# A change to a kernel

A Trainium2 kernel in Tile. Each change is traced through the code before it is run; then its result is given, and at the end why.

## The inputs

From the reference program:

~~~python
D_MODEL = 2048
BATCH = 1
SEQ = 256
DEPTH = 1
HEAD_DIM = 128
H_A = 4
H_B = 6
H_C = 6
N_HEADS = H_A + H_B + H_C
H_SOFT = H_B + H_C
MIX_WIDTH = N_HEADS * HEAD_DIM
N_BRANCH = 3
D_FF = -(-(8 * D_MODEL) // (3 * 256)) * 256
Q_BLOCK = 128
MOBA_BLOCK = 256
MOBA_TOPK = 3
MOBA_Q_CHUNK = 32
DILATIONS = ((128, 1), (512, 4), (2048, 16))
BAND_BLOCK = 128
N_BUCKETS = 32
MAX_DISTANCE = 2048
RMS_EPS = 1e-6
NEG_INF = -1e30
kernel_name = 'hybrid_sb_moba_dilated_block'
_drawn_inputs = setup_inputs
def setup_inputs(seed: int = 0) -> dict:
    key = jax.random.key(seed)
    ks = jax.random.split(key, 11)
    def nrm(k, shape, s):
        return jax.random.normal(k, shape, jnp.float32) * s
    return {
        'x': nrm(ks[0], (BATCH, SEQ, D_MODEL), 1.0),
        'g_mix': 1.0 + nrm(ks[1], (DEPTH, D_MODEL), 0.02),
        'w_in': nrm(ks[2], (DEPTH, D_MODEL, 3 * MIX_WIDTH + N_BRANCH * D_MODEL), D_MODEL ** -0.5),
        'q_gain': 1.0 + nrm(ks[3], (DEPTH, H_SOFT, HEAD_DIM), 0.02),
        'k_gain': 1.0 + nrm(ks[4], (DEPTH, H_SOFT, HEAD_DIM), 0.02),
        'w_branch': nrm(ks[5], (DEPTH, MIX_WIDTH, D_MODEL), (MIX_WIDTH / N_BRANCH) ** -0.5),
        'w_out': nrm(ks[6], (DEPTH, D_MODEL, D_MODEL), D_MODEL ** -0.5),
        'g_ffn': 1.0 + nrm(ks[7], (DEPTH, D_MODEL), 0.02),
        'w_gu': nrm(ks[8], (DEPTH, D_MODEL, 2 * D_FF), D_MODEL ** -0.5),
        'w_down': nrm(ks[9], (DEPTH, D_FF, D_MODEL), D_FF ** -0.5),
        'rel_bias': nrm(ks[10], (N_BUCKETS, H_SOFT), 0.5),
    }
def setup_inputs(seed=0):
    import zlib
    import numpy as np
    out = dict(_drawn_inputs(seed))
    spreads = {}
    factors = {'g_mix': 5.4, 'q_gain': 8.0, 'k_gain': 8.0, 'g_ffn': 4.011}
    for name, (base, spread) in spreads.items():
        noise = np.random.default_rng([zlib.crc32(name.encode()), seed]).standard_normal(out[name].shape)
        drawn = base * np.exp(spread * noise) if base else spread * noise
        out[name] = __import__('jax').numpy.asarray(drawn.astype(out[name].dtype))
    for name, factor in factors.items():
        out[name] = (out[name] * factor).astype(out[name].dtype)
    return out
~~~

## The kernel

This version passes the check below. Parts that the changes do not touch are left out, as marked.

~~~python
from contextlib import ExitStack
import numpy as np
import concourse.bass as bass
import concourse.tile as tile
from concourse import mybir
from concourse._compat import with_exitstack
F32 = mybir.dt.float32
F32R = mybir.dt.float32r
U16 = mybir.dt.uint16
AF = mybir.ActivationFunctionType
ALU = mybir.AluOpType
AX = mybir.AxisListType
PSUM = bass.MemoryType.PSUM
DRAM = bass.MemoryType.DRAM
P = 128
D = 2048
S = 256
NT = S // P
KT = D // P
HD = 128
H_A, H_B, H_C = 4, 6, 6
NH = H_A + H_B + H_C
H_SOFT = H_B + H_C
D_FF = 5632
NF = D_FF // P
NB = 512
EPS = 1e-6
SCALE = HD ** -0.5
N_BUCKETS = 32
MAX_DISTANCE = 2048
NEG = -1e30
NDIST = 3 * P
PAR_AT = (0, KT, 2 * KT, 2 * KT + H_SOFT, 2 * KT + 2 * H_SOFT)
NPAR = PAR_AT[-1]
def distance_tables():
# ... lines 36 to 41 left out
    bucket = np.where(d < exact, np.maximum(d, 0), np.minimum(large, N_BUCKETS - 1))
    onehot = ((bucket[None, :] == np.arange(N_BUCKETS)[:, None]) & (d >= 0)[None, :]).astype(np.float32)
    count = (d <= P).astype(np.int64) + (d % 4 == 0) + (d % 16 == 0)
    causal = np.where(d >= 0, 0.0, NEG)
    dilated = np.where((d >= 0) & (count > 0), np.log(np.maximum(count, 1)), NEG)
    extra = np.concatenate([np.tile(causal, (H_B, 1)), np.tile(dilated, (H_C, 1))])
    return onehot, extra.astype(np.float32)
@with_exitstack
def hybrid_block(ctx: ExitStack, tc: tile.TileContext, x, rel_bias, w_in, w_branch, w_out, w_gu, w_down, xT, gains,
                 onehot, extra, out):
    nc = tc.nc
    x, out = x[0], out[0]
    w_in, w_branch, w_out, w_gu, w_down = (w[0] for w in (w_in, w_branch, w_out, w_gu, w_down))
    consts = ctx.enter_context(tc.tile_pool(name="consts", bufs=1))
    small = ctx.enter_context(tc.tile_pool(name="small", bufs=2))
    acc = ctx.enter_context(tc.tile_pool(name="acc", bufs=2, space=PSUM))
    tr = ctx.enter_context(tc.tile_pool(name="tr", bufs=2, space=PSUM))
    pat = ExitStack()
    att = pat.enter_context(tc.tile_pool(name="att", bufs=1, space=PSUM))
    dram = ctx.enter_context(tc.tile_pool(name="dram", bufs=1, space=DRAM))
    consts.tile([P, 344], F32, name="fill")
    par = consts.tile([P, NPAR], F32, name="par")
    nc.scalar.dma_start(par, gains)
    g1, g2, q_gain, k_gain = (par[:, a:b] for a, b in zip(PAR_AT, PAR_AT[1:]))
    ident = consts.tile([P, P], F32, name="ident")
    nc.gpsimd.memset(ident, 0.0)
    tc.keep_in_program_order(nc.gpsimd.affine_select(out=ident, in_=ident, compare_op=ALU.not_equal, fill=1.0, base=0,
                                                     pattern=[[-1, P]], channel_multiplier=1))
    def pool(stack, name, side, bufs=1):
        return stack.enter_context(tc.tile_pool(name=name, bufs=bufs, side=side, reuse_waits="tile"))
    h2_stack, ph1, pm, pgx = ExitStack(), ExitStack(), ExitStack(), ExitStack()
    LINE = 512
    pool(ctx, "rim", "right").tile([P, (LINE - 32) // 4], F32, name="rim")
    wpool = pool(ctx, "wpool", "right", 5)
    scratch = pool(ctx, "scratch", "right", 12)
    gx = pool(pgx, "gx", "right", 2)
    def half_kb(dt=F32):
        return scratch.tile([P, NB], dt, name="sc")
    turn = ["ps", "qs"]
    def banks():
        turn.reverse()
        return [acc.tile([P, NB], F32, name=turn[1]) for _ in range(2)]
    def fetch(dst, src):
        tc.keep_in_program_order(nc.sync.dma_start(dst, src))
    def split(hi, lo, src, pin=False):
        for op in nc.scalar.copy(hi, src), nc.vector.tensor_sub(lo, src, hi.bitcast(F32)):
            if pin:
                tc.keep_in_program_order(op)
    def raw_weights(w, row0, c, col0):
        raw = wpool.tile([P, 2, NB], F32, name="w_raw", bufs=4)
        src = w[row0 + c * P: row0 + (c + 2) * P, col0: col0 + NB].rearrange("(k p) n -> p k n", p=P)
        return raw, nc.sync.dma_start(raw, src)
    split_count = [0]
    at_split = {}
    def after_split():
        split_count[0] += 1
        for step in at_split.pop(split_count[0], ()):
            step()
    def behind(n, step, *args):
        at_split.setdefault(n, []).append(lambda: step(*args))
    def weights(w, row0, k0, nk, col0):
        for c in range(k0, nk, 2):
            raw = raw_weights(w, row0, c, col0)[0]
            hi = wpool.tile([P, 2, NB], F32R, name="w_hi")
            lo = wpool.tile([P, 2, NB], F32R, name="w_lo")
            split(hi, lo, raw)
            after_split()
            for k in range(2):
                yield c + k, hi[:, k, :], lo[:, k, :]
    stages, slow_stages = [], []
    def advance(queue):
        while queue:
            try:
                next(queue[0])
                return
            except StopIteration:
                queue.pop(0)
    def finish_stages(queue):
        while queue:
            advance(queue)
    def project(acts, k0, w, row0, nk, col0, ps=None, done=0, upto=None):
        ps = ps or banks()
        for k, w_hi, w_lo in weights(w, row0, done, upto or nk, col0):
            if k:
                advance(stages)
            if k % 2 == 0 and k:
                advance(slow_stages)
            for t in range(NT):
                product(ps[t], *acts.plain(t, k0 + k), w_hi, w_lo, k == 0, k == nk - 1)
        return ps
    def by_turns(ps, w):
        return ps.rearrange("p (j l) -> p j l", l=2), w.rearrange("p (l j) -> p j l", l=2)
    def product(ps, ah, al, wh, wl, start=False, stop=False):
        how = dict(skip_group_check=True)
        (ps, wh), (_, wl) = by_turns(ps, wh), by_turns(ps, wl)
        nc.tensor.matmul(ps, ah, wh, start=start, stop=False, **how)
        nc.tensor.matmul(ps, ah, wl, start=False, stop=False, **how)
        nc.tensor.matmul(ps, al, wh, start=False, stop=stop, **how)
    def rsqrt_mean(dst, ss, n, cols, engine=nc.vector):
        v = small.tile([P, cols], F32, name=f"rs_v{cols}")
        engine.tensor_scalar(v, ss, 1.0 / n, EPS, op0=ALU.mult, op1=ALU.add)
        y = small.tile([P, cols], F32, name=f"rs_y{cols}")
        nc.scalar.activation(y, v, AF.Ln)
        nc.scalar.activation(y, y, AF.Exp, scale=-0.5)
        t = small.tile([P, cols], F32, name=f"rs_t{cols}")
        for it in range(2):
            engine.tensor_mul(t, y, y)
            engine.tensor_mul(t, t, v)
            engine.tensor_scalar(t, t, -0.5, 1.5, op0=ALU.mult, op1=ALU.add)
            engine.tensor_mul(dst if it else y, y, t)
    def transpose4(src):
        pt = tr.tile([P, 4, P], F32, name="tr")
        for i in range(4):
            nc.tensor.transpose(pt[:, i, :], src[:, i * P:(i + 1) * P], ident)
        return pt
    class Columns:
        def __init__(self, pl, name, nk):
            self.hi, self.lo = (pl.tile([P, nk, S], F32R, name=f"{name}_{n}") for n in ("hi", "lo"))
        def put(self, c, t, src, pin=False):
            k, q = slice(4 * c, 4 * c + 4), slice(t * P, (t + 1) * P)
            split(self.hi[:, k, q], self.lo[:, k, q], src, pin)
        def plain(self, t, k):
            return self.hi[:, k, t * P:(t + 1) * P], self.lo[:, k, t * P:(t + 1) * P]
    def sum_steps(t0, t1):
        a11, a12, a21, a22 = (a[:, 2 * kh:2 * kh + 2, :] for a in (t0, t1) for kh in range(2))
        yield nc.vector.tensor_sub(a22, a21, a22)
        yield nc.vector.tensor_sub(a21, a11, a21)
        yield nc.vector.tensor_sub(a11, a22, a11)
        yield nc.vector.tensor_add(a12, a12, a11)
    def sums(t0, t1):
        for _ in sum_steps(t0, t1):
            pass
    SUM_AT = {3: (1, 0), 5: (1, 1), 6: (0, 0), 7: (0, 1)}
    class Sums:
        def __init__(self, pl, name, wc, alloc=True):
            self.wc, self.name, self.s = wc, name, {}
            if alloc:
                for c in wc:
                    self.place(pl, c)
        def place(self, pl, c):
            self.s[c] = [pl.tile([P, 4, S], F32R, name=f"{self.name}_s{n}{c}") for n in ("hi", "lo")]
        def put_sums(self, c, t0, t1, whole=None):
            sums(t0, t1)
            if whole is not None:
                split(*self.s[c], whole)
            else:
                for t, a in enumerate((t0, t1)):
                    split(*[x[:, :, t * P:(t + 1) * P] for x in self.s[c]], a)
        def form(self, f, c, j):
            if f in SUM_AT:
                kh, t = SUM_AT[f]
                return [x[:, 2 * kh + j, t * P:(t + 1) * P] for x in self.s[c]]
            return self.plain(*{1: (0, 4 * c + j), 2: (0, 4 * c + 2 + j), 4: (1, 4 * c + 2 + j)}[f])
    class Chunks(Sums):
        def __init__(self, pl, name, n, wc, alloc=True):
            super().__init__(pl, name, wc, False)
            self.t = {}
            if alloc:
                for c in range(n):
                    self.place(pl, c)
        def place(self, pl, c):
            if c in self.wc:
                super().place(pl, c)
                self.t[c] = [[pl.tile(sh, F32R, name=f"{self.name}_{t}{n}{c}") for n in ("hi", "lo")]
                             for t, sh in enumerate(([P, 4, P], [P, 2, P]))]
            else:
                self.t[c] = [pl.tile([P, 4, S], F32R, name=f"{self.name}_{n}{c}") for n in ("hi", "lo")]
        def put(self, c, t, src, pin=False):
            if c in self.wc:
                split(*self.t[c][t], src[:, 2:4] if t else src, pin)
            else:
                split(*[x[:, :, t * P:(t + 1) * P] for x in self.t[c]], src, pin)
        def plain(self, t, k):
            c, i = k // 4, k % 4
            if c in self.wc:
                return [x[:, i - 2 if t else i] for x in self.t[c][t]]
            return [x[:, i, t * P:(t + 1) * P] for x in self.t[c]]
    class Both(Sums):
        def __init__(self, pl, cols, wc):
            super().__init__(pl, "b", wc)
            self.plain = cols.plain
    WC = (0, 1)
    def load(w, k, col0, pl=None, pin=False):
        raw = pl.tile([P, 2, NB], F32, name="g_raw", bufs=6 if pl is gx else 4) if pl else wpool.tile([P, 2, NB], F32, name="w_raw", bufs=4)
        (nc.sync.dma_start if w is w_down and not pin else fetch)(raw, w[k * P:(k + 2) * P, col0:col0 + NB].rearrange("(k p) n -> p k n", p=P))
        return raw
    def parts(src):
        hi = wpool.tile([P, 2, NB], F32R, name="w_hi")
        lo = wpool.tile([P, 2, NB], F32R, name="w_lo")
        split(hi, lo, src)
        advance(stages)
        in_pairs[0] += 1
        if in_pairs[0] % 2:
            advance(slow_stages)
        after_split()
        return hi, lo
    in_pairs = [0]
    def snapshot(ps):
        sb = half_kb()
        nc.scalar.copy(sb, ps)
        return sb
    def add_into(dsts, srcs):
        for d, a in zip(dsts, srcs):
            tc.keep_in_program_order(nc.vector.tensor_add(d, d, a))
    def quarter(acts, w, kh, col0):
        return [load(w, 4 * c + 2 * kh, col0, gx) for c in acts.wc]
    def by_dma(w, colA):
        return w is w_in or (w is w_gu and colA == 0)
    def begin_pair(acts, w, colA, colB, seed=False):
        b11, b12 = (quarter(acts, w, 0, col0) for col0 in (colA, colB))
        p11 = [parts(b) for b in b11]
        u = [gx.tile([P, 2, NB], F32, name="u") for _ in acts.wc]
        for a, b, d in zip(b11, b12, u):
            nc.vector.tensor_add(d, a, b)
        if by_dma(w, colA):
            for c, b in zip(acts.wc, b12):
                rows = w[(4 * c + 2) * P:(4 * c + 4) * P, colB:colB + NB].rearrange("(k p) n -> p k n", p=P)
                tc.keep_in_program_order(nc.gpsimd.dma_start(b, rows, accum_op=ALU.add))
        b21 = quarter(acts, w, 1, colA)
        return p11, b12, u, b21, [parts(b) for b in (u if seed else b21)], seed
    def project_pair(acts, w, colA, colB, begun=None, nxt=None):
        cols = (colA, colB)
        X, Y = banks()
        Z, V = others()
        def form(ps, f, srcs, start, stop, split=False):
            for i, c in enumerate(acts.wc):
                wh, wl = srcs[i] if split else parts(srcs[i])
                for j in range(2):
                    product(ps, *acts.form(f, c, j), wh[:, j], wl[:, j], start and i + j == 0,
                            stop and i + j == len(acts.wc))
        def rest(n, k, p0, p1, start=False, stop=False, raw=None):
            wh, wl = parts(raw or load(w, k, cols[n]))
            for t, ps in ((1, p1), (0, p0)):
                for j in range(2):
                    product(ps, *acts.plain(t, k + j), wh[:, j], wl[:, j], bool(start and t == 1 and j == 0), stop and j == 1)
        ks = [k for c in range(KT // 4) if c not in acts.wc for k in (4 * c, 4 * c + 2)]
        p11, b12, u, b21, second, seed = begun or begin_pair(acts, w, colA, colB)
        form(X, 1, p11, True, True, True)
        if seed:
            nc.scalar.copy(Y, X)
            form(Z, 5, second, True, True, True)
            nc.scalar.copy(V, Z)
            form(Y, 2, b21, False, False)
        else:
            s1 = snapshot(X)
            form(Y, 2, second, True, False, True)
            form(Z, 5, u, True, True)
            z5 = snapshot(Z)
        first = [load(w, k, cols[1]) for k in ks[:2]]
        b22 = quarter(acts, w, 1, colB)
        rest(1, ks[0], Z, V, start=not seed, raw=first[0])
        rest(1, ks[1], Z, V, raw=first[1])
        add_into(u, b22)
        form(X, 6, u, False, True)
        x2 = snapshot(X)
        rest(1, ks[2], Z, V)
        if not by_dma(w, colA):
            add_into(b12, b22)
        form(X, 7, b12, False, True)
        x3 = snapshot(X)
        rest(1, ks[3], Z, V, stop=True)
        if seed:
            nc.vector.tensor_sub(x3, V, x3)
            c22 = x3
        else:
            nc.vector.tensor_sub(z5, z5, x3)
            c22 = half_kb()
            nc.vector.tensor_add(c22, V, z5)
        form(Z, 3, b22, False, True)
        c12 = half_kb()
        nc.vector.tensor_sub(c12, Z, x2)
        for k in ks[:2]:
            rest(0, k, Y, X)
        add_into(u, b21)
        form(X, 4, u, False, False)
        for k in ks[2:]:
            rest(0, k, Y, X, stop=k == ks[-1])
        ahead = begin_pair(*nxt) if nxt else None
        c11 = Y
        if not seed:
            c11 = half_kb()
            nc.vector.tensor_add(c11, Y, s1)
        return (c11, X, c12, c22), ahead
    def idle(n):
        nothing = tr.tile([P, NB], F32, name="tr")
        ones = nc.const_aps.tensor(1.0, [P, NB], mybir.dt.bfloat16)
        for _ in range(n):
            tc.keep_in_program_order(nc.tensor.matmul(nothing, ones[:, :P], ones, start=True, stop=True))
    x1 = dram.tile([NT, P, D], F32, name="x1")
    p1 = pool(ph1, "p1", "left")
    o_raw = p1.tile([P, NH, S], F32, name="o_raw")
    h = Columns(p1, "h", KT)
    hs = Both(p1, h, WC)
    pa = pool(pat, "pa", "left", 2)
    def load_x(c, queue):
        xc = [half_kb() for _ in range(NT)]
        for t in range(NT):
            queue(xc[t], x[t * P:(t + 1) * P, c * NB:(c + 1) * NB])
        return xc
    def squares(xc, dst, c):
        for t in range(NT):
            nc.scalar.activation(half_kb(), xc[t], AF.Square, accum_out=dst[:, t, c:c + 1])
    ss1 = small.tile([P, NT, 4], F32, name="ss1", bufs=1)
    rstd = small.tile([P, NT], F32, name="rstd", bufs=1)
    gq = consts.tile([P, H_SOFT], F32, name="gq")
    V0 = 2 * NH * HD
    G0 = 3 * NH * HD + D + NB
    ONE_BY_ONE, BOTH = 4, 8
    x_raw = o_raw
    def fetch_x(k, n):
        fetch(x_raw[:, k:k + n, :], xT[:, k:k + n, :])
    def pairs_of_rows(k, col):
        return w_in[k * P:(k + 2) * P, col:col + NB].rearrange("(k p) n -> p k n", p=P)
    RAW = {(k, col): wpool.tile([P, 2, NB], F32, name="w_raw", bufs=4) for k in range(0, ONE_BY_ONE, 2) for col in (V0, G0)}
    tc.keep_in_program_order(nc.scalar.preload_act_table_set("natural_log_exp_and_others"))
    for k in range(ONE_BY_ONE):
        for col in (V0, G0):
            if k and col == V0:
                fetch_x(k, 1)
            fetch(RAW[k - k % 2, col][:, k % 2], w_in[k * P:(k + 1) * P, col:col + NB])
            if k == 0 and col == V0:
                fetch_x(k, 1)
    fetch_x(ONE_BY_ONE, BOTH - ONE_BY_ONE)
    idle(8)
    def x_high(k):
        nc.scalar.activation(h.hi[:, k, :], x_raw[:, k, :], AF.Copy, scale=g1[:, k:k + 1])
    def x_low(k):
        return nc.vector.scalar_tensor_tensor(h.lo[:, k, :], x_raw[:, k, :], g1[:, k:k + 1], h.hi[:, k, :].bitcast(F32),
                                       op0=ALU.mult, op1=ALU.subtract)
    first_banks = {V0: banks(), G0: banks()}
    how = dict(skip_group_check=True, stop=False)
    def first_products(col, k, hi, lo):
        for n, w in ((0, hi), (1, hi), (0, lo)):
            for t in range(NT):
                out, cols = by_turns(first_banks[col][t], w[:, k % 2])
                nc.tensor.matmul(out, h.plain(t, k)[n], cols, start=k + n == 0 and w is hi, **how)
    with tc.manual_schedule(engines={mybir.EngineType.PE, mybir.EngineType.DVE, mybir.EngineType.Activation}):
        for k in range(ONE_BY_ONE):
            if k % 2 == 0:
                words = {col: [wpool.tile([P, 2, NB], F32R, name=n) for n in ("w_hi", "w_lo")] for col in (V0, G0)}
            if k:
                x_high(k)
            else:
                nc.vector.tensor_scalar(h.hi[:, 0, :], x_raw[:, 0, :], g1[:, :1], None, op0=ALU.mult)
            for col in (V0, G0):
                raw, (hi, lo) = RAW[k - k % 2, col][:, k % 2], words[col]
                nc.scalar.copy(hi[:, k % 2], raw)
                if col == V0:
# ... lines 390 to 393 left out
    def rest_of_x():
        for k in range(BOTH, KT):
            x_high(k)
            tc.keep_in_program_order(x_low(k))
            if k % 2 == 0:
                rows.append(load_x(len(rows), fetch))
            if k in (12, 13, 15):
                squares(rows[(12, 13, 15).index(k)], ss1, (12, 13, 15).index(k))
            yield
    def first_norm():
        for c in range(3, 4):
            squares(rows[c], ss1, c)
            yield
        sst = small.tile([P, NT], F32, name="sst", bufs=1)
        nc.vector.tensor_reduce(sst, ss1, op=ALU.add, axis=AX.X)
        rsqrt_mean(rstd, sst, D, NT, nc.gpsimd)
        yield
    def sums_of_h():
        chunks = [x_raw[:, 4 * c:4 * c + 4, :] for c in WC]
        def gain(c):
            tc.keep_in_program_order(nc.vector.tensor_mul(chunks[c], chunks[c],
                                                          g1[:, 4 * c:4 * c + 4, None].to_broadcast([P, 4, S])))
            return sum_steps(*(chunks[c][:, :, t * P:(t + 1) * P] for t in range(NT)))
        def put(n):
            split(*hs.s[WC[n]], chunks[n], True)
        for op in gain(0):
            tc.keep_in_program_order(op)
        for _ in range(4):
            yield
        steps = gain(1)
        yield
        put(0)
        yield
        for n, op in enumerate(steps):
            tc.keep_in_program_order(op)
            if n % 2:
                yield
        put(1)
        yield
    rest = [rest_of_x()]
    slow_stages.append(sums_of_h())
    for k in range(ONE_BY_ONE, BOTH, 2):
        for n in range(2):
            x_high(k + n)
            x_low(k + n)
        for col in (V0, G0):
            raw = wpool.tile([P, 2, NB], F32, name="w_raw", bufs=4)
            fetch(raw, pairs_of_rows(k, col))
            hi, lo = (wpool.tile([P, 2, NB], F32R, name=n) for n in ("w_hi", "w_lo"))
            split(hi, lo, raw)
# ... lines 444 to 446 left out
            if k + 2 == BOTH:
                advance(rest)
            if (k, col) != (ONE_BY_ONE, V0):
                advance(slow_stages)
        if k == ONE_BY_ONE:
            for n in (BOTH, BOTH + 4):
                fetch_x(n, 4)
    stages.extend((*rest, first_norm()))
    def keep_before(blk, fill=0.0):
        nc.gpsimd.affine_select(out=blk, in_=blk, compare_op=ALU.is_gt, fill=fill, base=0,
                                pattern=[[0, 2], [1, P]], channel_multiplier=-1)
    signs = half_kb()
    nc.gpsimd.memset(signs[:, :2 * P], -1.0)
    nc.gpsimd.affine_select(out=signs[:, :P], in_=signs[:, :P], compare_op=ALU.is_gt, fill=0.0, base=0,
                            pattern=[[-1, P]], channel_multiplier=1)
    neg = pa.tile([P, 2 * P], F32R, name="neg", bufs=1)
    nc.scalar.copy(neg, signs[:, :2 * P])
    neg_after, neg_ones = neg[:, :P], neg[:, P:]
    vec = dram.tile([H_SOFT, NDIST], F32, name="vec")
    def parameters():
        tc.keep_in_program_order(nc.vector.tensor_mul(gq, q_gain, k_gain))
        tc.keep_in_program_order(nc.vector.tensor_scalar(gq, gq, SCALE, None, op0=ALU.mult))
        yield
        oh_sb, ex_sb, rb_sb = (half_kb() for _ in range(3))
# ... lines 471 to 476 left out
        pb = tr.tile([P, 4 * P], F32, name="tr")
# ... lines 478 to 486 left out
    def backwards(a):
        return a[..., ::-1]
    W0, W1 = 2 * S, 2 * P
    def diag_blocks(a):
        return (a[:, 0:W0].rearrange("p (h q) -> p h q", h=2)[:, :, 0:P],
                a[:, W0:W0 + W1].rearrange("p (h q) -> p h q", h=2))
    def finish(h0, po):
        nc.scalar.copy(o_raw[:, h0:h0 + 2, :], po)
    def stick_breaking(hl, qT, kT, v):
        z = att.tile([P, 2 * NB], F32, name="att")
# ... lines 497 to 502 left out
        l = pa.tile([P, n], F32, name="p", bufs=1)
# ... lines 504 to 506 left out
        sp = pa.tile([P, n], F32, name="pT", bufs=1)
        sp_hi = pa.tile([P, n], F32R, name="sp_hi", bufs=1)
        lo = half_kb(F32R), pa.tile([P, W1], F32R, name="sp_lo", bufs=1)
# ... lines 510 to 522 left out
        c = att.tile([P, 2 * NB], F32, name="att")
# ... lines 524 to 533 left out
        po = tr.tile([P, 2, S], F32, name="tr")
# ... lines 535 to 540 left out
    def softmax_pair(h0, hl, qT, kT, v, bias):
        s = att.tile([P, 2 * NB], F32, name="att")
# ... lines 543 to 548 left out
        p = pa.tile([P, n], F32, name="p", bufs=1)
# ... lines 550 to 553 left out
        st = pa.tile([P, 3, 4], F32, name="sm_st")
# ... lines 555 to 564 left out
        for _ in range(5):
            yield
        pT2 = pa.tile([P, 6 * P], F32, name="pT", bufs=1)
        pTs = [pT2[:, :3 * P], pT2[:, 3 * P:]]
        for i in range(2):
            pt = tr.tile([P, 4 * P], F32, name="tr")
# ... lines 571 to 577 left out
        po = tr.tile([P, 2, S], F32, name="tr")
# ... lines 579 to 582 left out
        finish(h0, po)
    def turn_out(src, room):
        halves = room[:, NB:].bitcast(U16).rearrange("p (b n) -> p b n", b=2)
        tc.keep_in_program_order(nc.scalar.copy(halves, src.bitcast(U16).rearrange("p (n b) -> p b n", b=2)))
        turned = room[:, :NB].bitcast(U16).rearrange("p (k q) -> p k q", k=8)
        tc.keep_in_program_order(nc.scalar.dma_start_transpose(turned, halves.rearrange("p b n -> p (b n)")))
    def turn_in(room):
        words = room[:, NB:]
        turned = room[:, :NB].bitcast(U16).rearrange("p (b k q) -> p b k q", b=2, k=4)
        tc.keep_in_program_order(nc.scalar.copy(words.bitcast(U16).rearrange("p (k q b) -> p b k q", b=2, k=4), turned))
        return words.rearrange("p (k q) -> p k q", k=4)
    joined = []
    def rows_to_columns(g, sbs, dst):
        if g:
            ss = pa.tile([P, 4 * NT * 2], F32, name="ss", bufs=1)
# ... lines 598 to 605 left out
            rr = pa.tile([P, 4 * NT * 2], F32, name="rr", bufs=1)
# ... lines 607 to 624 left out
    def until_joined(g):
        while len(joined) < 4 * (g + 1):
            yield
    def attention(g, qT, kT, v):
        biases = []
        if g:
            for hl in (0, 2):
                bias = pa.tile([P, 2, S], F32, name="bias")
# ... lines 633 to 641 left out
    gate_mem = dram.tile([3, 4, NT, P, NB], F32, name="gate_mem")
    def opened(gt, src, t):
        return nc.scalar.activation(gt, src, AF.Sigmoid, scale=rstd[:, t:t + 1])
    def keep_gate(c, b, srcs):
        for t in reversed(range(NT)):
            gt = kept[c, b][t] if (c, b) in kept else half_kb()
            if (c, b) in unopened:
                nc.scalar.copy(gt, srcs[t])
            else:
                opened(gt, srcs[t], t)
            if (c, b) not in kept:
                nc.gpsimd.dma_start(gate_mem[b, c, t], gt)
    heads = {}
    def keep_v(g, ps):
        heads["v", g] = v = pa.tile([P, NT, NB], F32, name="v")
        def scaled():
            for t in range(NT):
                nc.scalar.activation(v[:, t, :], ps[t], AF.Copy, scale=rstd[:, t:t + 1])
            yield
        if g:
            finish_stages([scaled()])
        else:
            stages.append(scaled())
    def attend(g):
        slow_stages.append(until_joined(g))
        slow_stages.append(attention(g, *heads["qk", g], heads["v", g]))
        slow_stages.append(mark(g))
    done = []
    def mark(g):
        done.append(g)
        return
        yield
    def finish_heads(g):
        while g not in done:
            advance(slow_stages)
    def keep_qk(g, q0, q1, k0, k1):
        sbs = []
        if not g:
            q_scale = small.tile([P, NT], F32, name="sst", bufs=1)
            nc.gpsimd.tensor_scalar(q_scale, rstd, SCALE, None, op0=ALU.mult)
        for t, (src, own) in enumerate(((q0, True), (q1, False), (k0, True), (k1, True))):
            sb = src if own else half_kb()
            nc.scalar.activation(sb, src, AF.Copy, scale=(rstd if g or t >= NT else q_scale)[:, t % NT:t % NT + 1])
            sbs.append(sb)
        heads["qk", g] = qkT = [pa.tile([P, 4, S], F32, name=f"{n}T") for n in "qk"]
        if g:
            stages.append(rows_to_columns(g, sbs, qkT))
        else:
            slow_stages.append(rows_to_columns(g, sbs, qkT))
            slow_stages.append(attention(g, *qkT, heads["v", g]))
            slow_stages.append(mark(g))
    chunks = [(c, b) for c in range(4) for b in range(3)]
    chunks = chunks[4:] + chunks[:4]
    unopened = chunks[:2]
    rooms = [o_raw[:, k:k + 4, :].rearrange("p k q -> p (k q)") for k in range(0, NH, 4)]
    def keep_in(rooms, first, second):
        kept[first], kept[second] = ([room[:, n:n + NB] for room in rooms] for n in (0, NB))
    kept = {}
    keep_in(rooms[:2], (0, 0), (0, 1))
    units = [("v", 0), ("gate", chunks[0]), ("qk", 0), ("qk", 1), ("vv", (1, 2)), ("qk", 2), ("qk", 3),
             ("vg", (3, chunks[1]))]
    units += [("gates", chunks[i:i + 2]) for i in range(2, len(chunks), 2)]
    def gate_col(c, b):
        return 3 * NH * HD + b * D + c * NB
    def pair_of(kind, what):
        if kind == "qk":
            return hs, w_in, what * NB, NH * HD + what * NB
        if kind == "gates":
            return hs, w_in, gate_col(*what[0]), gate_col(*what[1])
        if kind == "vv":
            return hs, w_in, V0 + what[0] * NB, V0 + what[1] * NB
        if kind == "vg":
            return hs, w_in, V0 + what[0] * NB, gate_col(*what[1])
    def in_turn():
        turn.reverse()
        return [acc.tile([P, NB], F32, name=turn[1]) for _ in range(2)]
    def beside():
        return [acc2.tile([P, NB], F32, name=n) for n in "zv"]
    def split_o(k):
        split(o.hi[:, k:k + 4, :], o.lo[:, k:k + 4, :], o_raw[:, k:k + 4, :], True)
    others = in_turn
    ahead = None
    for (kind, what), after in zip(units, units[1:] + [(None, None)]):
        if kind == "gates" and what[0] == chunks[6]:
            finish_stages(slow_stages)
            pat.close()
            acc2 = ctx.enter_context(tc.tile_pool(name="acc2", bufs=1, space=PSUM))
            others = beside
            o = Columns(pool(ph1, "o", "left"), "o", NH)
            turned = pool(ph1, "rooms", "left", NT)
            rooms[2:2] = [turned.tile([P, 2 * NB], F32, name="room") for _ in range(NT)]
            keep_in(rooms[2:4], (1, 0), (0, 2))
            for i in range(NH // 8):
                at_split[split_count[0] + 10 * i + 8] = [lambda k=4 * i: split_o(k)]
        nxt = pair_of(*after)
        if kind in ("qk", "gates", "vv", "vg"):
            ps, ahead = project_pair(*pair_of(kind, what), ahead, nxt)
            if others is in_turn:
                turn.reverse()
        else:
            ps = project(h, 0, w_in, 0, KT, V0 + what * NB if kind == "v" else gate_col(*what),
                         *((first_banks[V0 if kind == "v" else G0], BOTH) if what in (0, chunks[0]) else ()))
            ahead = begin_pair(*nxt) if nxt else None
        if kind != "v":
            finish_stages(stages)
        if kind == "v":
            keep_v(what, ps)
        elif kind == "vv":
            finish_heads(0)
            for i, g in enumerate(what):
                keep_v(g, ps[NT * i:NT * (i + 1)])
            attend(1)
        elif kind == "vg":
            finish_heads(1)
            keep_v(what[0], ps[:NT])
            keep_gate(*what[1], ps[NT:])
            attend(3)
        elif kind == "qk":
            if what == 3:
                finish_heads(1)
            keep_qk(what, *ps)
            if what == 2:
                attend(2)
        elif kind == "gate":
            keep_gate(*what, ps)
        else:
            keep_gate(*what[1], ps[2:])
            keep_gate(*what[0], ps[:2])
    pgx.close()
    m = Columns(pool(pm, "pm", "right"), "m", KT)
    LAST_H = 2
    def to_m(c, srcs, rooms, out_at, in_at):
        n = split_count[0]
        for t in range(NT):
            behind(n + out_at[t], turn_out, srcs[t], rooms[t])
            behind(n + in_at[t], lambda t: m.put(c, t, turn_in(rooms[t]), True), t)
    def take_gate(gt, src):
        gt.append(half_kb())
        fetch(gt[-1], src)
    behind(split_count[0] + 1, split_o, 8)
    behind(split_count[0] + 3, split_o, 12)
    ahead_gates = {}
    for c in range(4):
        turning = [rooms[(NT * c + t) % len(rooms)] for t in range(NT)]
        ms = [room[:, :NB] for room in turning]
        for b, (k0, nk) in enumerate(((0, H_A), (H_A, H_B), (H_A + H_B, H_C))):
            gt = ahead_gates.pop((c, b), None) or list(kept.get((c, b), ()))
            for t in range(NT):
                if (c, b) in unopened:
                    behind(split_count[0] + 1 + t, lambda t, gt: tc.keep_in_program_order(opened(gt[t], gt[t], t)), t, gt)
                elif not gt:
                    behind(split_count[0] + 1 + t, take_gate, gt, gate_mem[b, c, t])
            if (c, b + 1) in unopened:
                ahead_gates[c, b + 1] = []
                for t in range(NT):
                    behind(split_count[0] + 1 + t, take_gate, ahead_gates[c, b + 1], gate_mem[b + 1, c, t])
            ps = project(o, k0, w_branch, k0 * P, nk, c * NB)
            for t in range(NT):
                if b == 0:
                    nc.vector.tensor_mul(ms[t], ps[t], gt[t])
                else:
                    nc.vector.tensor_mul(gt[t], ps[t], gt[t])
                    nc.vector.tensor_add(ms[t], ms[t], gt[t])
        if c == unopened[-1][0]:
            tc.keep_in_program_order(nc.scalar.preload_act_table_set("natural_log_exp_and_others"))
        to_m(c, ms, turning, *(((4, 7), (10, 12)) if c < 3 else ((4, 5), (8, 8))))
    def out_of_rows(src, rooms, pl, name, bufs):
        rooms.append(pl.tile([P, 2, NB], F32, name=name, bufs=bufs).rearrange("p k n -> p (k n)"))
        turn_out(src, rooms[-1])
    def into_h(c, t, rooms):
        words = turn_in(rooms[t])
        nc.vector.tensor_mul(words, words, g2[:, 4 * c:4 * c + 4, None].to_broadcast([P, 4, P]))
        h2.put(c, t, words)
    def next_h(c, xc):
        n, rooms = split_count[0], []
        out_at, in_at = ((4, 8), (11, 14)) if c < 1 else ((4, 7), (9, 11))
        for t in range(NT):
            behind(n + out_at[t], lambda t: out_of_rows(xc[t], rooms, gx, "g_raw", 6), t)
            behind(n + in_at[t], into_h, c, t, rooms)
        if c in WC:
            behind(n + in_at[1] + 1, lambda: h2.put_sums(c, *[r[:, NB:].rearrange("p (k q) -> p k q", k=4) for r in rooms]))
    def next_h_now(c, xc):
        for _ in range(4 - c):
            yield
        for t in range(NT):
            pt = transpose4(xc[t])
            hs = half_kb().rearrange("p (k q) -> p k q", k=4)
            nc.vector.tensor_mul(hs, pt, g2[:, 4 * c:4 * c + 4, None].to_broadcast([P, 4, P]))
            h2.put(c, t, hs)
            yield
    ss2 = small.tile([P, NT, 4], F32, name="ss2", bufs=1)
    def keep_x1(c, ps, xc):
        for t in range(NT):
            nc.vector.tensor_add(xc[t], ps[t], xc[t])
            behind(split_count[0] + (6, 9)[t], lambda t: tc.keep_in_program_order(
                nc.scalar.dma_start(x1[t, :, c * NB:(c + 1) * NB], xc[t])), t)
        squares(xc, ss2, c)
        if c < LAST_H:
            next_h(c, xc)
        else:
            stages.append(next_h_now(c, xc))
    for c in range(4):
        xc = [half_kb() for _ in range(NT)]
        for t in range(NT):
            behind(split_count[0] + (1, 2)[t], lambda t: fetch(xc[t], x[t * P:(t + 1) * P, c * NB:(c + 1) * NB]), t)
        if c == 0:
            ps = project(m, 0, w_out, 0, KT, 0, upto=12)
            second = project(m, 0, w_out, 0, KT, NB, upto=4)
            project(m, 0, w_out, 0, KT, 0, ps, 12)
        elif c == 1:
            ps = project(m, 0, w_out, 0, KT, NB, second, 4)
        else:
            ps = project(m, 0, w_out, 0, KT, c * NB)
        if c == 0:
            ph1.close()
            pe = pool(ctx, "pe", "left")
            WD = (4, 6, 8)
            ORDER = [0, 1, 2, 4, 3, 6, 5, 8, 7, 9, 10]
            EARLY = 3
            a = Chunks(None, "a", NF // 4, WD, False)
            for e in ORDER[:EARLY]:
                a.place(pe, e)
            h2 = Chunks(pool(h2_stack, "h2p", "left"), "h", KT // 4, WC)
            gx = pool(h2_stack, "gx2", "left", 2)
        if c == 3:
            ahead = begin_pair(h2, w_gu, 0, D_FF)
        keep_x1(c, ps, xc)
    pm.close()
    pr = pool(ctx, "pr", "right")
    gd = pool(ctx, "gd", "right", 4)
    rstd2 = small.tile([P, NT], F32, name="rstd2", bufs=1)
    def second_norm():
        sst2 = small.tile([P, NT], F32, name="sst2", bufs=1)
        nc.vector.tensor_reduce(sst2, ss2, op=ALU.add, axis=AX.X)
        rsqrt_mean(rstd2, sst2, D, NT, nc.gpsimd)
        for _ in range(8):
            yield
        tc.keep_in_program_order(nc.scalar.preload_act_table_set("silu_and_others"))
        yield
    stages.append(second_norm())
    a_mem = dram.tile([NF // 4, P, 4, S], F32, name="a_mem")
    PAIR = 22
    def into_a(c, t, rooms):
        words = turn_in(rooms[t])
        if c < EARLY:
            behind(split_count[0] + (7, 10)[t], a.put, c, t, words, True)
        else:
            tc.keep_in_program_order(nc.scalar.dma_start(a_mem[c, :, :, t * P:(t + 1) * P], words))
    def to_a(c, srcs, out_at, in_at, room):
        n, rooms = split_count[0], []
        for t in range(NT):
            behind(n + out_at[t], lambda t: out_of_rows(srcs[t], rooms, *room(t)), t)
            behind(n + in_at[t], into_a, c, t, rooms)
    for c in range(D_FF // NB):
        nxt = (h2, w_gu, (c + 1) * NB, D_FF + (c + 1) * NB, True) if c + 1 < D_FF // NB else None
        (g0, g1_, u0, u1), ahead = project_pair(h2, w_gu, c * NB, D_FF + c * NB, ahead, nxt)
        sg = [half_kb() for _ in range(NT)]
        for t, (g, u) in enumerate(((g0, u0), (g1_, u1))):
            nc.scalar.activation(sg[t], g, AF.Silu, scale=rstd2[:, t:t + 1])
            nc.vector.scalar_tensor_tensor(sg[t], u, rstd2[:, t:t + 1], sg[t], op0=ALU.mult, op1=ALU.mult)
        if c < 9:
            to_a(c, sg, (14, 18), (PAIR + 3, PAIR + 7), lambda t: (pr, "a_raw", 2))
        elif c == 9:
            to_a(c, sg, (6, 10), (14, 18), lambda t: (gd, "g_raw", 4))
        else:
            behind(split_count[0] + 3, lambda: a.place(pd, c))
            for t in range(NT):
                behind(split_count[0] + 3 + t, lambda t: a.put(c, t, transpose4(sg[t])), t)
    def fetch_a(c):
        raw = pr.tile([P, 2, NB], F32, name="a_raw", bufs=2).rearrange("p k (j q) -> p (k j) q", j=2)
        nc.sync.dma_start(raw, a_mem[c])
        return raw
    def take_a(pl, c, raw):
        a.place(pl, c)
        if c in WD:
            t0, t1 = (raw[:, :, t * P:(t + 1) * P] for t in range(NT))
            a.put(c, 0, t0, True)
            a.put(c, 1, t1, True)
            a.put_sums(c, t0, t1, raw)
        else:
            split(*a.t[c], raw, True)
    h2_stack.close()
    pd = pool(ctx, "pd", "left")
    def take_rest():
        cs = ORDER[EARLY:-1]
        raws = [fetch_a(c) for c in cs[:2]]
        for i, (c, steps) in enumerate(zip(cs, (4, 6, 5, 6, 6, 6, 7, 7))):
            for _ in range(steps):
                yield
            take_a(pd, c, raws.pop(0))
            if i + 2 < len(cs):
                raws.append(fetch_a(cs[i + 2]))
    stages.append(take_rest())
    def more_sums(cs, rooms):
        raws = []
        for c in cs:
            raws.append(pr.tile([P, 2, NB], F32, name="a_raw", bufs=2).rearrange("p k (j q) -> p (k j) q", j=2))
            nc.gpsimd.dma_start(raws[-1], a_mem[c])
        yield
        for c, raw, e in zip(cs, raws, rooms):
            a.s[c] = [pe.tile([P, 4, S], F32R, name=f"a_{n}{e}") for n in ("hi", "lo")]
            a.put_sums(c, *(raw[:, :, t * P:(t + 1) * P] for t in range(NT)), raw)
            yield
    def down_pair(c0, mine, spare, queues, more=(), pace=(6, 1)):
        by_seven = WD + more
        with_sums = more_sums(more, ORDER)
        advance([with_sums])
        own = dict(zip(((0, 0), (1, 0), (0, 1), (1, 1)), mine()))
        begun = set()
        xc = {}
        def take_x1():
            for t in range(NT):
                for n in range(2):
                    xc[t, n] = half_kb()
                    fetch(xc[t, n], x1[t, :, c0 + n * NB:c0 + (n + 1) * NB])
                    yield
        x1_back = take_x1()
        def into(ps, lhs, wh, wl, last=False):
            for j in range(2):
                product(ps, *lhs(j), wh[:, j], wl[:, j], id(ps) not in begun, last and j == 1)
                begun.add(id(ps))
        def rest(c, n, kh, last=False):
            k = 4 * c + 2 * kh
            wh, wl = parts(load(w_down, k, c0 + n * NB))
            for t in range(NT):
                into(own[t, n], lambda j: a.plain(t, k + j), wh, wl, last)
        def form(ps, f, c, src, last=False):
            wh, wl = parts(src)
            into(ps, lambda j: a.form(f, c, j), wh, wl, last)
        def seven(c, f1, f5, f6, f7, last):
            def quarter(kh, n, pin=False):
                return load(w_down, 4 * c + 2 * kh, c0 + n * NB, gd, pin and c0 == 0 and c == by_seven[0])
# ... lines 974 to 977 left out
            u = gd.tile([P, 2, NB], F32, name="u", bufs=1)
# ... lines 979 to 996 left out
        def combine(f1, f5, f6, f7):
            s1 = snapshot(f1)
            nc.vector.tensor_add(xc[0, 0], xc[0, 0], s1)
            nc.vector.tensor_add(s1, f6, s1)
            s3 = half_kb()
# ... lines 1002 to 1010 left out
        def by_sevens():
            f = spare()
            for c in by_seven:
                yield from seven(c, *f, c == by_seven[-1])
            yield from combine(*f)
        sevens = by_sevens()
        plain = [(c, n, kh) for c in ORDER if c not in by_seven for kh in range(2) for n in range(2)]
        for i, at in enumerate(plain[:-4]):
# ... lines 1019 to 1026 left out
        for _ in sevens:
# ... lines 1028 to 1039 left out
    def in_acc():
        return banks() + banks()
    def elsewhere():
        return [acc2.tile([P, NB], F32, name=n) for n in "zv"] + [tr.tile([P, NB], F32, name="tr") for _ in range(2)]
    down_pair(0, in_acc, elsewhere, (nc.scalar, nc.gpsimd))
    down_pair(2 * NB, elsewhere, in_acc, (nc.scalar, nc.sync), (5, 7), (3, 2))
_INS = ["x", "rel_bias"]
_WEIGHTS = ["w_in", "w_branch", "w_out", "w_gu", "w_down"]
def kernel(**inputs):
# ... lines 1049 to 1061 left out
    for name, a in given.items():
        arrays[f"in_{name}"] = a
        args.append(nc.dram_tensor(f"in_{name}", a.shape, mybir.dt.from_np(a.dtype), kind="ExternalInput").ap())
    args.append(nc.dram_tensor("out_0", (1, S, D), F32, kind="ExternalOutput").ap())
# ... lines 1066 to 1070 left out
~~~

## The check

Each version is built for the chip and then run in the instruction-level simulator with its race detector on. The run must end, and the outputs must be finite and agree with the reference within bounds. A version can fail by a data race, a semaphore race, a deadlock, NaN or inf, wrong values, a read of memory that it has not written, or a refusal by the build. The simulator fills memory that was never written with NaN and refuses most reads of bytes that still belong to an earlier tile. Tile gives a tile its slot at its first write; tiles of one tag take their slots in the order in which the code first writes them, while other ready work may be reordered; a deadlock over slots is found when the kernel is built.

## Change 1, to the kernel above

~~~diff
--- before.py
+++ after.py
@@ -74,6 +74,7 @@
     pool(ctx, "rim", "right").tile([P, (LINE - 32) // 4], F32, name="rim")
     wpool = pool(ctx, "wpool", "right", 5)
     scratch = pool(ctx, "scratch", "right", 12)
+    ph = pool(pgx, "ph", "right")
     gx = pool(pgx, "gx", "right", 2)
     def half_kb(dt=F32):
         return scratch.tile([P, NB], dt, name="sc")
@@ -294,12 +295,15 @@
         add_into(u, b22)
         form(X, 6, u, False, True)
         x2 = snapshot(X)
-        rest(1, ks[2], Z, V)
+        middle = ks[2:1 + len(ks) // 2]
+        for k in middle:
+            rest(1, k, Z, V)
         if not by_dma(w, colA):
             add_into(b12, b22)
         form(X, 7, b12, False, True)
         x3 = snapshot(X)
-        rest(1, ks[3], Z, V, stop=True)
+        for k in ks[2 + len(middle):]:
+            rest(1, k, Z, V, stop=k == ks[-1])
         if seed:
             nc.vector.tensor_sub(x3, V, x3)
             c22 = x3
@@ -330,8 +334,8 @@
     x1 = dram.tile([NT, P, D], F32, name="x1")
     p1 = pool(ph1, "p1", "left")
     o_raw = p1.tile([P, NH, S], F32, name="o_raw")
-    h = Columns(p1, "h", KT)
-    hs = Both(p1, h, WC)
+    h = Columns(ph, "h", KT)
+    hs = Both(ph, h, WC)
     pa = pool(pat, "pa", "left", 2)
     def load_x(c, queue):
         xc = [half_kb() for _ in range(NT)]
@@ -769,12 +773,20 @@
             keep_gate(*what[0], ps[:2])
     pgx.close()
     m = Columns(pool(pm, "pm", "right"), "m", KT)
+    pair_stack = ExitStack()
+    m_sums = Both(pool(pair_stack, "ms", "right"), m, (0,))
+    gx = pool(pair_stack, "gx3", "right", 2)
     LAST_H = 2
+    def into_m(c, t, room, words):
+        words.append(turn_in(room))
+        m.put(c, t, words[-1], True)
     def to_m(c, srcs, rooms, out_at, in_at):
-        n = split_count[0]
+        n, words = split_count[0], []
         for t in range(NT):
             behind(n + out_at[t], turn_out, srcs[t], rooms[t])
-            behind(n + in_at[t], lambda t: m.put(c, t, turn_in(rooms[t]), True), t)
+            behind(n + in_at[t], into_m, c, t, rooms[t], words)
+        if c in m_sums.wc:
+            behind(n + in_at[1] + 1, lambda: m_sums.put_sums(c, *words))
     def take_gate(gt, src):
         gt.append(half_kb())
         fetch(gt[-1], src)
@@ -796,6 +808,8 @@
                 for t in range(NT):
                     behind(split_count[0] + 1 + t, take_gate, ahead_gates[c, b + 1], gate_mem[b + 1, c, t])
             ps = project(o, k0, w_branch, k0 * P, nk, c * NB)
+            if (c, b) == (3, 2):
+                ahead = begin_pair(m_sums, w_out, 0, NB, True)
             for t in range(NT):
                 if b == 0:
                     nc.vector.tensor_mul(ms[t], ps[t], gt[t])
@@ -804,7 +818,7 @@
                     nc.vector.tensor_add(ms[t], ms[t], gt[t])
         if c == unopened[-1][0]:
             tc.keep_in_program_order(nc.scalar.preload_act_table_set("natural_log_exp_and_others"))
-        to_m(c, ms, turning, *(((4, 7), (10, 12)) if c < 3 else ((4, 5), (8, 8))))
+        to_m(c, ms, turning, *(((4, 7), (10, 12)) if c < 3 else ((3, 4), (8, 9))))
     def out_of_rows(src, rooms, pl, name, bufs):
         rooms.append(pl.tile([P, 2, NB], F32, name=name, bufs=bufs).rearrange("p k n -> p (k n)"))
         turn_out(src, rooms[-1])
@@ -814,7 +828,7 @@
         h2.put(c, t, words)
     def next_h(c, xc):
         n, rooms = split_count[0], []
-        out_at, in_at = ((4, 8), (11, 14)) if c < 1 else ((4, 7), (9, 11))
+        out_at, in_at = ((1, 3), (6, 8)) if c < 1 else ((4, 7), (9, 11))
         for t in range(NT):
             behind(n + out_at[t], lambda t: out_of_rows(xc[t], rooms, gx, "g_raw", 6), t)
             behind(n + in_at[t], into_h, c, t, rooms)
@@ -840,29 +854,31 @@
             next_h(c, xc)
         else:
             stages.append(next_h_now(c, xc))
-    for c in range(4):
-        xc = [half_kb() for _ in range(NT)]
-        for t in range(NT):
-            behind(split_count[0] + (1, 2)[t], lambda t: fetch(xc[t], x[t * P:(t + 1) * P, c * NB:(c + 1) * NB]), t)
-        if c == 0:
-            ps = project(m, 0, w_out, 0, KT, 0, upto=12)
-            second = project(m, 0, w_out, 0, KT, NB, upto=4)
-            project(m, 0, w_out, 0, KT, 0, ps, 12)
-        elif c == 1:
-            ps = project(m, 0, w_out, 0, KT, NB, second, 4)
-        else:
-            ps = project(m, 0, w_out, 0, KT, c * NB)
-        if c == 0:
-            ph1.close()
-            pe = pool(ctx, "pe", "left")
-            WD = (4, 6, 8)
-            ORDER = [0, 1, 2, 4, 3, 6, 5, 8, 7, 9, 10]
-            EARLY = 3
-            a = Chunks(None, "a", NF // 4, WD, False)
-            for e in ORDER[:EARLY]:
-                a.place(pe, e)
-            h2 = Chunks(pool(h2_stack, "h2p", "left"), "h", KT // 4, WC)
-            gx = pool(h2_stack, "gx2", "left", 2)
+    def take_x(cs, at):
+        xc = [[half_kb() for _ in range(NT)] for c in cs]
+        for i, c in enumerate(cs):
+            for t in range(NT):
+                behind(split_count[0] + at + NT * i + t,
+                       lambda i, c, t: fetch(xc[i][t], x[t * P:(t + 1) * P, c * NB:(c + 1) * NB]), i, c, t)
+        return xc
+    xc = take_x((0, 1), 6)
+    ps, _ = project_pair(m_sums, w_out, 0, NB, ahead)
+    pair_stack.close()
+    ph1.close()
+    pe = pool(ctx, "pe", "left")
+    WD = (4, 6, 8)
+    ORDER = [0, 1, 2, 4, 3, 6, 5, 8, 7, 9, 10]
+    EARLY = 3
+    a = Chunks(None, "a", NF // 4, WD, False)
+    for e in ORDER[:EARLY]:
+        a.place(pe, e)
+    h2 = Chunks(pool(h2_stack, "h2p", "left"), "h", KT // 4, WC)
+    gx = pool(h2_stack, "gx2", "left", 2)
+    for c in range(2):
+        keep_x1(c, ps[NT * c:NT * (c + 1)], xc[c])
+    for c in range(2, 4):
+        xc, = take_x((c,), 1)
+        ps = project(m, 0, w_out, 0, KT, c * NB)
         if c == 3:
             ahead = begin_pair(h2, w_gu, 0, D_FF)
         keep_x1(c, ps, xc)
~~~

### Trace

1. The diff in order.
   - `ph` is a new right-side pool on `pgx`, below `gx`. `h` (`h_hi`, `h_lo`) and `hs` move into it from `p1`.
   - `project_pair`: the fixed `ks[2]` and `ks[3]` become `middle = ks[2:1 + len(ks) // 2]` and `ks[2 + len(middle):]`, so that a different number of plain chunks works.
   - After `pgx.close()`: a `pair_stack` holds `ms` (`m_sums`, wc `(0,)`) and `gx3`, and `gx` is rebound.
   - `to_m`: collects `words` and schedules `m_sums.put_sums` for chunk 0. Chunk 3 timing goes from `((4, 5), (8, 8))` to `((3, 4), (8, 9))`.
   - `begin_pair(m_sums, w_out, 0, NB, True)` is called at `(3, 2)`. `next_h` timing for c = 0 goes to `((1, 3), (6, 8))`.
   - The first two `w_out` column blocks go through `project_pair`. `take_x` fetches their x tiles. The pool closing and the `h2` placement follow.

2. Pools and space. `h` is 2 × 16 × 256 × 4 B = 32 KiB and `hs` is 16 KiB, so `ph` is 48 KiB. While `ph` lives, the move only changes side, so the sum of the two sides is the same. After `pgx.close()` the left has `o_raw` 16, `o` 32 and rooms 8 = 56 KiB, against 104 before. The right swaps 48 + 32 for `m` 32 + `ms` 8 + `gx3` 32 = 72 KiB, where the old code had `m` alone at 32. That is 128 against 136 KiB, so the phase shrinks. Once `pair_stack` and `ph1` close, `pe`, `h2p` and `gx2` sit beside `m` as before.

3. Close order and last reads. Is `h` read after its pool closes? Its readers are `project(h, ...)`, `hs` in `pair_of`, and `hs.s` in `sums_of_h`, all inside the loop over `units`, which ends before `pgx.close()`. `gx` is entered after `ph`, so the stack closes last-in first. `pair_stack` was entered after `pm` and closes before it. This holds.

4. `middle` for old callers. With two chunks in `wc`, `len(ks)` is 4, `middle = ks[2:3]`, and the rest is `ks[3:]` with stop on `ks[-1]`: the old sequence. With wc `(0,)`, `ks = [4, 6, 8, 10, 12, 14]`, `middle = [8, 10]`, and the rest is `[12, 14]`. The `form` flag `i + j == len(acts.wc)` is true only at i = 0, j = 1, which is the last product. `by_dma(w_out, 0)` is False, so `add_into(b12, b22)` runs. The flags close.

5. Sums of chunk 0. Are they written before `form(Z, 5, ...)`? With n0 the count after branch chunk 0, `put_sums` runs at n0 + 13, after the two `into_m` calls at n0 + 10 and n0 + 12. Each branch chunk takes 2 + 3 + 3 = 8 splits, so n0 + 13 falls in chunk 2. `rooms` has six entries, so chunk 3 returns to rooms 0 and 1 only after n0 + 16. `m.put` is called before `sums` overwrites the words. No fault there.

6. Are chunks 2 and 3 of `m` written before the pair reads them? This needs the split count. Chunk 2 has n2, with puts at n2 + 10 and n2 + 12. Chunk 3's projections bring the count to n2 + 8. `begin_pair` then calls `parts` once for `p11` and once for `second`, giving n2 + 10. The call stands before the `to_m` of c = 3, so that `to_m` records n = n2 + 10. Chunk 2's second put is therefore at n + 2, and chunk 3's puts are at n + 8 (t = 0) and n + 9 (t = 1).

7. The splits inside `project_pair`, by hand. `form(X, 1, p11, ..., True)` and `form(Z, 5, second, ..., True)` use ready parts and count nothing.
   - `form(Y, 2, b21, ...)`: n + 1.
   - `rest` k = 4: n + 2. k = 6: n + 3.
   - `form(X, 6, u, ...)`: n + 4.
   - `rest` k = 8: n + 5. k = 10: n + 6.
   - `form(X, 7, b12, ...)`: n + 7.
   - `rest` k = 12: n + 8. k = 14: n + 9.
   
   Chunk 1 was put at (n2 − 8) + 12 = n − 6 at the latest, and chunk 2 (k = 8) has its second put at n + 2, before n + 5. Both close.

8. Now k = 12, the first read of chunk 3. In `rest`, `parts(...)` runs first; its `after_split()` takes the count to n + 8 and runs only `into_m(3, 0, ...)`, which writes `m` k 12–15, columns 0–127. Then `for t, ps in ((1, p1), (0, p0))` emits `product(ps, *acts.plain(t, k + j), ...)` with t = 1 first: `m.hi[:, 12, 128:256]`, `m.lo[:, 12, 128:256]`, then k = 13. Their only writer is `m.put(3, 1, ...)` at n + 9, inside the `parts` of k = 14, traced after these products.

9. Can something else have written those bytes or count an extra split? `Columns.put` is the only writer of `m`, one call per (c, t). `split_count` rises only in `after_split`, called here from `weights` and `parts`; neither `take_x`, `quarter` nor `snapshot` call it. Could Tile order the write first? It derives dependencies from the traced order: with the read traced first, the later write becomes a write after read and must wait for it. The old schedule was safe: both puts at 8, and k = 12 read at the ninth split (six for `upto=12`, two for `upto=4`).

10. What the read finds. The tiles `m_hi` and `m_lo` got their space from earlier chunks' puts, over the space where `h` stood in `ph`: first in the pool, same 16 KiB sizes, same side. So these columns hold bytes of an earlier tile, never written as `m`. The simulator refuses that read.

11. Remaining places. `next_h` for c = 0 and c = 1 together queues four `g_raw` rooms from `gx2`, within 6. The scratch pool holds four x tiles, `x2`, `x3` and `c12`, within 12. X and Y come from `acc`, Z and V from `acc2`, so the banks differ. The omitted kernel tail does not bear on this.

12. Weighing. The single fault is the t = 1 half of chunk 3, put one split too late for k = 12 and 13. It is fixed by traced order, so it is met on every schedule, at the ninth-to-last stage of the `w_out` pair, before any output. Wrong values or NaN would only follow if the read were let through. The forecast is a refused read of bytes not written.

Verdict before the run: it reads memory that it has not written, or goes out of bounds (chance of passing: 4 in 100).

### Result

The version read memory that it had not written, or went out of bounds.

~~~text
RuntimeError: Attempt to read data for sbuf tensor m_hi_4829 (id: 950) accessed memory that's potentially conflicting with
  - h_lo_102 (line 160, id: 10)
~~~

## Trying a fix

Step 8 found it: `m_hi_4829` is read at k = 12, t = 1 before its put at n + 9. The earlier tile named is `h_lo_102`, not the first tile `h_hi` that step 10 implied. A repair must trace both chunk 3 puts by n + 8.

~~~diff
--- before.py
+++ after.py
@@ -819,5 +819,5 @@
         if c == unopened[-1][0]:
             tc.keep_in_program_order(nc.scalar.preload_act_table_set("natural_log_exp_and_others"))
-        to_m(c, ms, turning, *(((4, 7), (10, 12)) if c < 3 else ((3, 4), (8, 9))))
+        to_m(c, ms, turning, *(((4, 7), (10, 12)) if c < 3 else ((3, 4), (8, 8))))
     def out_of_rows(src, rooms, pl, name, bufs):
         rooms.append(pl.tile([P, 2, NB], F32, name=name, bufs=bufs).rearrange("p k n -> p (k n)"))
~~~

Both chunk 3 puts now run in the `after_split()` at n + 8, inside the `parts` that precedes the k = 12 products, so Tile sees write before read. The turn-outs stay at n + 3 and n + 4, and no tile is added. What remains is a fault hidden behind this one, in the seeded `w_out` pair's bank use or in the later x and `h2` schedule; the counts there show none. Chance of passing: 90 in 100.

The patched version passed the check.

The run confirms that both puts at n + 8 let the `w_out` pair end with right values in the simulator; the patched version was not run on a chip. The patch cures the fault and gives up the one split between chunk 3's two puts. "A repair must trace both chunk 3 puts by n + 8" is too strong: a later first read of k = 12 and 13 would also satisfy the order.

## Why change 1 failed

The deciding rule is that Tile takes dependencies from the traced order: a product traced before the put that fills its columns is ordered ahead of it, so the put waits for the read. Before the change both puts of chunk 3 ran at the eighth split, ahead of its first read, which protected these lines. A chip would multiply stale bytes, in `m_hi` those of `h_lo`, and give wrong numbers (not run).

The trace in hindsight. Steps 7 and 8 decided it. Steps 3, 8, 10 and 12 are each false in a detail. Step 3: "all inside the loop over `units`" is wrong, since `x_low` and `first_products` read `h`, and `sums_of_h` is first advanced, before that loop; its conclusion stands, as these too come before `pgx.close()`. Step 8: "runs only `into_m(3, 0, ...)`" is wrong, since `take_x((0, 1), 6)` also sets a fetch of an x tile at n + 8; that fetch writes nothing in `m`. Step 10: "first in the pool" would set `m_hi` over `h_hi`, but the message names `h_lo`; the bytes are still an earlier tile's. Step 12: "at the ninth-to-last stage of the `w_out` pair"; the read follows the eighth of 17 splits in `project_pair`, with nine after it, so it is the tenth from last. The patched version's pass settles that the moved pool, the generalised `middle` and the chunk 0 sums hold together in the simulator.

To carry over. When writes are scheduled by a split counter and the consumer loop is replaced, recount the splits to each chunk's first read, including which row half is read first. Each half must be written at or before the last split that precedes its own first read in the trace.
